# A change to a kernel

A Trainium2 kernel in raw Bass. Each change is traced through the code before it is run; then its result is given, and at the end why.

## The inputs

From the reference program:

~~~python
D_MODEL = 1024
BATCH = 1
SEQ = 512
DEPTH = 2
N_A_LAYERS = DEPTH // 2
N_B_LAYERS = DEPTH - N_A_LAYERS
HEAD_DIM = 64
SB_HEADS = D_MODEL // HEAD_DIM
NSA_HEADS = D_MODEL // HEAD_DIM
NSA_KV_GROUPS = 4
NSA_HPG = NSA_HEADS // NSA_KV_GROUPS
CMP_LEN = 32
CMP_STRIDE = 16
CMP_HIDDEN = 256
SEL_LEN = 64
SEL_TOPK = 16
WINDOW = 512
D_FF = 4 * D_MODEL
ROPE_THETA = 500000.0
ROT_DIM = HEAD_DIM // 4
Q_BLOCK = 128
NORM_EPS = 1e-5
NEG = -1e30
FORCED_SCORE = 1e6
DEPTH_2 = 1
MIX_WIDTH = D_MODEL
SWA_Q_HEADS = 8
SWA_KV_HEADS = 2
SWA_GROUP = SWA_Q_HEADS // SWA_KV_HEADS
WINDOW_2 = 128
BLOCK = 128
DIFF_HEADS = 4
DIFF_VDIM = 2 * HEAD_DIM
SWA_Q_COLS = SWA_Q_HEADS * HEAD_DIM
SWA_KV_COLS = SWA_KV_HEADS * HEAD_DIM
DIFF_QK_COLS = DIFF_HEADS * 2 * HEAD_DIM
DIFF_V_COLS = DIFF_HEADS * DIFF_VDIM
IN_COLS = SWA_Q_COLS + 2 * SWA_KV_COLS + 2 * DIFF_QK_COLS + DIFF_V_COLS
SWA_OUT = SWA_Q_HEADS * HEAD_DIM
DIFF_OUT = DIFF_HEADS * DIFF_VDIM
MEM_LEN = 256
CROSS_HEADS = 4
def setup_inputs(seed=0):
    out = dict(first_inputs(seed))
    for name, value in second_inputs(seed + 1).items():
        if name != "x":
            out[name + "_2"] = value
    return out
def setup_inputs(seed=0):
    import zlib
    import numpy as np
    out = dict(_drawn_inputs(seed))
    spreads = {}
    factors = {'kv_norm': 8.0,
     'nsa_gate_b': 4.53,
     'g_mix_2': 4.641,
     'sinks_2': 8.0,
     'lambda_q1_2': 6.379,
     'lambda_k1_2': 4.569,
     'lambda_k2_2': 4.039,
     'g_diff_2': 5.433,
     'g_cross_2': 8.0,
     'g_mem_2': 8.0,
     'g_mlp_2': 10.011,
     'g_final_2': 8.33}
    for name, (base, spread) in spreads.items():
        noise = np.random.default_rng([zlib.crc32(name.encode()), seed]).standard_normal(out[name].shape)
        drawn = base * np.exp(spread * noise) if base else spread * noise
        out[name] = __import__('jax').numpy.asarray(drawn.astype(out[name].dtype))
    for name, factor in factors.items():
        out[name] = (out[name] * factor).astype(out[name].dtype)
    return out
~~~

## The kernel

This version passes the check below. Parts that the changes do not touch are left out, as marked.

~~~python
import concourse.bass as bass
from concourse import mybir
from concourse.alu_op_type import AluOpType as ALU
from contextlib import ExitStack
import numpy as np
F32 = mybir.dt.float32
F32R = mybir.dt.float32r
I32 = mybir.dt.int32
ACT = mybir.ActivationFunctionType
AXL = mybir.AxisListType
P = 128
S = 512
D = 1024
KT = D // P
QT = S // P
MEM = 256
HD = 64
BLK = 256
CH = 4
NCMP = 31
NCP = 32
EPS = 1e-5
NEG = -1e30
BIG = 3e38
# ... lines 25 to 40 left out
QOFF = {3: 0, 2: 512, 0: 896, 1: 1024}
KOFF = {0: 0, 1: 512, 3: 896, 2: 1024}
CW = 1280
def build_program(nc, dram, out, upto=None):
    b = FIRST
    last_block = NBLK if upto is None else upto
    with ExitStack() as ctx:
        base = [(nc.sbuf_base + 63) // 64 * 64]
        def place(name, shape, dt=F32, at=None):
            size = 4 * int(np.prod(shape[1:]))
            size = (size + 31) // 32 * 32
            if at is None:
                at = base[0]
                base[0] += size
            return nc.alloc_sbuf_tensor_at(name, shape, dt, offset=at)
        def sem(name):
            return ctx.enter_context(nc.semaphore(name))
        KB = 1024
        x = place("x_res", [P, KT, S])
        HOFF = base[0]
# ... lines 61 to 67 left out
        AOFF = base[0]
        base[0] += 48 * KB
        NOFF = base[0]
        nrm = place("nrm", [P, 2, S])
        rstd = place("rstd", [P, S])
        XOFF = base[0]
        v_slc = place("v_slc", [P, QT, 256])
        v_win = place("v_win", [P, QT, 256])
# ... lines 76 to 88 stand in the diff
        sinT = place("sinT", [P, S])
        gain = place("gain", [P, len(GAINS), KT])
        gate_b = place("gate_b", [P, 48])
        sinks = place("sinks", [P, 8])
        nsink = place("nsink", [P, 8])
        cpos = place("cpos", [P, 2, 16])
        w2c = place("w2c", [P, 2, 2, HD])
        anyv = place("anyv", [P, 4])
# ... lines 97 to 100 left out
        stat_max, stat_nm, stat_sum, stat_rc, stat_fac, stat_sink = (small[:, :, k, :] for k in range(6))
# ... lines 102 to 120 left out
        q_rot = place("q_rot", [P, KT, S], at=AOFF + 16 * KB)
        probs = place("probs", [P, 2, CW], at=HOFF)
        probsT = place("probsT", [P, 2, CW], at=HOFF + 10 * KB)
        nq_rot = place("nq_rot", [P, 2, S], at=HOFF + 20 * KB)
        nq_plain = place("nq_plain", [P, 2, S], at=HOFF + 24 * KB)
        nk_slc = place("nk_slc", [P, S], at=HOFF + 28 * KB)
        nk_win = place("nk_win", [P, S], at=HOFF + 30 * KB)
        nv_slc = place("nv_slc", [P, QT, HD], at=NOFF)
# ... lines 129 to 136 stand in the diff
        va = place("va", [P, QT, P], at=AOFF + 26 * KB)
        vd = place("vd", [P, QT, 512], at=AOFF + 28 * KB)
        ka_dup = place("ka_dup", [P, 2, S], at=AOFF + 36 * KB)
        od = place("od", [P, 4, S], at=AOFF + 40 * KB)
        aq_s = place("aq_s", [P, 2, S], at=HOFF + 20 * KB)
        ak_s = place("ak_s", [P, S], at=HOFF + 24 * KB)
        av_s = place("av_s", [P, QT, HD], at=NOFF)
        dq_s = place("dq_s", [P, S], at=HOFF + 26 * KB)
# ... lines 145 to 153 left out
        ps = ctx.enter_context(nc.psum_tensor("ps", [P, 8, S], F32))
        flat = ps[:, :, :].rearrange("p a b -> p (a b)")
        sc = flat[:, 0:3 * S]
        pt = flat[:, 3 * S:6 * S]
# ... lines 158 to 162 left out
        out_stored, shifted, dup_k, dup_a = sem("out_stored"), sem("shifted"), sem("dup_k"), sem("dup_a")
        sq_ready, sq_used, std_ready, rstd_ready = sem("sq_ready"), sem("sq_used"), sem("std_ready"), sem("rstd_ready")
        y_ready, hhi_ready, h_ready, xn_ready = sem("y_ready"), sem("hhi_ready"), sem("h_ready"), sem("xn_ready")
        relu_ready, hid_y, hid_hi, hid_ready = sem("relu_ready"), sem("hid_y"), sem("hid_hi"), sem("hid_ready")
        (b_qk, b_v, z_done, zs_ready, nabs_ready, e_ready, l_ready, sp_ready, cum_done, arg_ready, a_ready, bpv_done,
         bhi_done, blo_done) = (sem("b_" + n) for n in ("qk", "v", "z", "zs", "nabs", "e", "l", "sp", "cum", "arg", "a",
                                                       "pv", "hi", "lo"))
        (st_qk, st_v, s_done, mx_ready, nm_ready, p_ready, esink_ready, den_ready, rc_ready, fac_ready, pn_ready, t_done,
         pt_copied, pv_done, ohi_done, olo_done) = (sem("s_" + n) for n in (
             "qk", "v", "s", "mx", "nm", "p", "esink", "den", "rc", "fac", "pn", "t", "ptc", "pv", "ohi", "olo"))
        b_added, b_hi, b_split, half_ready, cgel, cexp, ccmp, ccmp_done = (sem("c_" + n) for n in (
            "add", "bhi", "bsplit", "half", "gel", "exp", "cmp", "done"))
        rope_mm, rope_a, rope_b, rope_ready = sem("rope_mm"), sem("rope_a"), sem("rope_b"), sem("rope_ready")
        gsum, gexp, g_ready, lam_s, lam_e, consts_ready = sem("gsum"), sem("gexp"), sem("g_ready"), sem("lam_s"), sem("lam_e"), sem("consts_ready")
        trig_v, trig_a = sem("trig_v"), sem("trig_a")
        dsq, dsum, dstd, drstd, dy, dhi, dlo = (sem("d_" + n) for n in ("sq", "sum", "std", "rstd", "y", "hi", "lo"))
        def wait(eng, s, value):
            if not isinstance(value, int) or value > 0:
# ... lines 181 to 186 stand in the diff
        for i, (name, src, n, at, mode) in enumerate([
                ("mix0", x, S, 0, "split"), ("mlp0", x, S, b["mlp0"], "split"), ("kv", x, S, b["kv"], "split"),
                ("mix1", x, S, b["q"], "split"), ("mlp1", x, S, b["mlp1"], "split"), ("final1", x, S, b["in"], "place"),
                ("mix2", x, S, b["in"], "split"), ("mem", mem, MEM, b["ckv"], "split"), ("cross", x, S, b["cq"], "split"),
                ("mlp2", x, S, b["mlp2"], "split"), ("final2", x, S, NBLK, "place")]):
            NORMS[name] = dict(i=i, s=splits, pl=places, src=src, n=n, at=at, mode=mode, g=GAINS.index(name))
            splits += mode == "split"
            places += mode == "place"
        def tensor_norm(pe, name):
            k = NORMS[name]
            wait(pe, std_ready, k["i"])
            wait(pe, tile_free, 4 + 2 * k["at"])
# ... lines 199 to 211 left out
            wait(act, tile_free, 4 + 2 * k["at"])
# ... lines 213 to 221 left out
                wait(act, tile_done, 2 * k["at"])
# ... lines 223 to 277 left out
        def tensor_block_T(pe, blk, par, r_hi, r_lo, n, ready=None, tiles=(0, 1)):
# ... lines 279 to 288 left out
        def tensor_block_N(pe, blk, par, plan):
            pe.wait_ge(split_ready, blk + 1)
            for j, parts in plan:
                pe.wait_ge(tile_free, 2 * blk + j + 1)
                for tt, c0, cn, at in parts:
                    for k in range(KT):
                        mm = three(pe, ps[:, 2 * par + j, at:at + cn], h_hi[:, k, tt * P:tt * P + P],
# ... lines 296 to 302 left out
        def tensor_linear_T(pe, first, n, r_hi, r_lo, tokens=S, ready=None):
# ... lines 304 to 309 left out
        def vector_linear(dve, first, n, evacuate):
            def step(i, u):
                next_split(dve, "vector", first, i, u)
                for j in (0, 1):
                    dve.wait_ge(tile_done, 2 * (first + 2 * i + u) + j + 1)
                    evacuate(i, u, j, 2 * ((first + u) % 2) + j).then_inc(tile_free, 1)
# ... lines 316 to 364 left out
        def vector_mlp(dve, m):
            first = b["mlp%d" % m]
            def body(c):
                for q in range(8):
# ... lines 369 to 371 left out
                    for j in (0, 1):
                        bank = ps[:, 2 * ((first + q) % 2) + j, :]
                        dve.wait_ge(tile_done, 2 * blk + j + 1)
                        if q >= 4:
                            t = 2 * (q - 4) + j
                            dve.tensor_tensor(x[:, t, :], bank, x[:, t, :], ALU.add).then_inc(tile_free, 1)
# ... lines 378 to 381 left out
                        wait(dve, hid_ready, n)
                        dve.scalar_tensor_tensor(out=hid_buf[:, 0, :], in0=bank, scalar=0.0, in1=relu_buf[:, t % 2, :],
                                                 op0=ALU.max, op1=ALU.mult).then_inc(tile_free, 1)
                        dve.wait_ge(tile_free, 2 * blk + j + 5)
                        dve.wait_ge(hid_hi, n + 1)
                        dve.tensor_tensor(o_lo[:, t, :], hid_buf[:, 0, :], f32(o_hi[:, t, :]), ALU.subtract).then_inc(hid_ready, 1)
            chunk_steps(dve, first, body)
        relu_buf = place("relu_buf", [P, 2, S], at=NOFF)
        hid_buf = place("hid_buf", [P, 1, S], at=NOFF + 4 * KB)
# ... lines 391 to 412 stand in the diff
            def z(it, u):
                n = 2 * it + u
                r = slice(HD * u, HD * u + HD)
                pe.wait_ge(b_qk, it + 1)
                wait(pe, zs_ready, n)
                for j in range(QT):
                    mm = pe.matmul(sc[:, KOFF[j]:KOFF[j] + S - P * j], sb_ks[r, P * j:P * j + P], sb_qs[r, P * j:S],
                                   start=True, stop=True)
                mm.then_inc(z_done, 1)
            def cum(it, u):
                n = 2 * it + u
                pe.wait_ge(sp_ready, n + 1)
                wait(pe, arg_ready, n)
                for j in range(QT):
                    for i in range(j, QT):
                        mm = pe.matmul(pt[:, KOFF[j] + P * (i - j):KOFF[j] + S - P * j], upper[:, :] if i == j else ones[:, :],
                                       spl[:, KOFF[i]:KOFF[i] + S - P * i], start=(i == j), stop=(i == QT - 1))
                mm.then_inc(cum_done, 1)
            def pv(it, u):
                n = 2 * it + u
                pe.wait_ge(a_ready, n + 1)
                pe.wait_ge(b_v, it + 1)
                wait(pe, blo_done, n)
                for j in range(QT):
# ... lines 437 to 443 stand in the diff
                act.wait_ge(nabs_ready, n + 1)
                act.activation(soft[:, :], soft[:, :], ACT.Exp).then_inc(e_ready, 1)
                act.wait_ge(e_ready, n + 1)
                act.activation(soft[:, :], soft[:, :], ACT.Ln, bias=1.0).then_inc(l_ready, 1)
            def weights(it, u):
                n = 2 * it + u
                act.wait_ge(arg_ready, n + 1)
                act.activation(stick[:, u, :], stick[:, u, :], ACT.Exp).then_inc(a_ready, 1)
            def high(it, u):
                n = 2 * it + u
# ... lines 454 to 465 stand in the diff
                                                   op0=ALU.mult, op1=ALU.min)
                ins.then_inc(zs_ready, 1)
                dve.wait_ge(zs_ready, n + 1)
                dve.scalar_tensor_tensor(out=soft[:, :], in0=zs[:, u, :], scalar=-1.0, in1=zs[:, u, :], op0=ALU.mult,
                                         op1=ALU.min).then_inc(nabs_ready, 1)
            def argument(it, u):
                n = 2 * it + u
                dve.wait_ge(cum_done, n + 1)
                wait(dve, bpv_done, n - 1)
                dve.tensor_tensor(stick[:, u, :], zs[:, u, :], pt[:, 0:CW], ALU.subtract).then_inc(arg_ready, 1)
            def softplus(it, u):
                n = 2 * it + u
                dve.wait_ge(l_ready, n + 1)
                wait(dve, cum_done, n)
                dve.scalar_tensor_tensor(out=spl[:, :], in0=zs[:, u, :], scalar=0.0, in1=soft[:, :], op0=ALU.max,
                                         op1=ALU.add).then_inc(sp_ready, 1)
            def low(it, u):
                n = 2 * it + u
# ... lines 484 to 502 stand in the diff
        def scores_causal(q, k):
            return [(sc[:, QOFF[t]:QOFF[t] + P * (t + 1)], q[:, P * t:P * t + P], k[:, 0:P * (t + 1)], True, True) for t in range(QT)]
        def turns_causal(par):
            return [(pt[:, KOFF[j] + P * (t - j):KOFF[j] + P * (t - j) + P], probs[:, par, QOFF[t] + P * j:QOFF[t] + P * j + P])
                    for j in range(QT) for t in range(j, QT)]
        def values_causal(o, v, par, first, last):
# ... lines 509 to 537 stand in the diff
        def swa_units():
            units = []
            for g in range(4):
                r = slice(HD * (g % 2), HD * (g % 2) + HD)
                par = g % 2
                o = ps[r, 6 + g % 2, :]
                scores, regions, turns, values = [], [], [], []
                for t in range(QT):
# ... lines 546 to 553 left out
                units.append(dict(par=par, head=g, branch=0, opens=True, closes=True, bank=6 + g % 2, rows=r, scores=scores,
                                  regions=regions, turns=turns, copy=(P, 7 * P), values=values))
            return units
        def diff_units():
            units = []
            for c in range(2):
                r = slice(HD * c, HD * c + HD)
                units.append(dict(par=c, head=0, branch=c, opens=(c == 0), closes=(c == 1), bank=6, rows=slice(0, P),
                                  scores=scores_causal(dq_s[r, :], dk_s[r, :]),
                                  regions=[(t, QOFF[t], P * (t + 1), m_causal[:, S - P * (t + 1):S]) for t in range(QT)],
                                  turns=turns_causal(c), copy=(P, CW),
                                  values=values_causal(ps[:, 6, :], lambda j: dv_s[:, j, :], c, c == 0, c == 1)))
            return units
        def cross_units():
            units = []
            for u in range(2):
                scores, values = [], []
# ... lines 571 to 574 left out
                for mt in range(2):
                    for j in range(2):
                        values.append((ps[:, 6 + mt, :], cv_s[:, j, MEM * u + P * mt:MEM * u + P * mt + P],
                                       probsT[:, u, S * j:S * j + S], j == 0, j == 1))
                units.append(dict(par=u, head=u, branch=0, opens=True, closes=True, bank=None, rows=slice(0, P), scores=scores,
                                  regions=[(t, MEM * t, MEM, None) for t in range(QT)],
                                  turns=[(pt[:, S * j + P * t:S * j + P * t + P], probs[:, u, MEM * t + P * j:MEM * t + P * j + P])
# ... lines 582 to 587 stand in the diff
                                        ("diff", 4, diff_units(), HD ** -0.5), ("cross", 2, cross_units(), MEM ** -0.5)]:
            closes = sum(u["closes"] for u in units)
            ATT[name] = dict(n0=n0, o0=o0, i0=i0, its=its, units=units, scale=scale, closes=closes)
            n0 += its * len(units)
            o0 += its * closes
            i0 += its
        def unit_no(a, it, v):
            return a["n0"] + len(a["units"]) * it + v
        def output_no(a, it, v):
            return a["o0"] + a["closes"] * it + sum(u["closes"] for u in a["units"][:v])
        def tensor_attention(pe, name):
            a = ATT[name]
            U = a["units"]
            def scores(it, v):
                if v == 0:
                    pe.wait_ge(st_qk, a["i0"] + it + 1)
                wait(pe, mx_ready, unit_no(a, it, v))
                for o, l, r, first, last in U[v]["scores"]:
                    mm = pe.matmul(o, l, r, start=first, stop=last)
                mm.then_inc(s_done, 1)
            def turn(it, v):
                pe.wait_ge(pn_ready, unit_no(a, it, v) + 1)
                wait(pe, pt_copied, unit_no(a, it, v))
                for o, i in U[v]["turns"]:
                    mm = pe.transpose(o, i, ident[:, :])
                mm.then_inc(t_done, 1)
            def values(it, v):
                pe.wait_ge(pt_copied, unit_no(a, it, v) + 1)
                if v == 0:
                    pe.wait_ge(st_v, a["i0"] + it + 1)
                if U[v]["opens"]:
                    back = 1 if name in ("nsa", "swa") else 0
                    wait(pe, olo_done, output_no(a, it, v) - back)
# ... lines 621 to 632 stand in the diff
                act.activation(probsT[0:rows, U[v]["par"], 0:width], pt[0:rows, 0:width], ACT.Copy).then_inc(pt_copied, 1)
# ... lines 634 to 639 stand in the diff
                    sk = sinks[:, bass.ds(h, 1)] if not isinstance(h, int) else sinks[:, h:h + 1]
                    for t in range(QT):
                        ins = act.activation(stat_sink[:, par, t:t + 1], stat_nm[:, par, t:t + 1], ACT.Exp, bias=sk)
                for t, at, w, mask in U[v]["regions"]:
                    ins = act.activation(probs[:, par, at:at + w], probs[:, par, at:at + w], ACT.Exp,
                                         bias=stat_nm[:, par, t:t + 1], accum_out=stat_sum[:, par, t:t + 1])
                ins.then_inc(p_ready, 1)
            def high(it, v):
                if not U[v]["closes"]:
                    return
                act.wait_ge(pv_done, unit_no(a, it, v) + 1)
                r = U[v]["rows"]
                if name == "nsa":
                    ins = act.activation(o_hi[r, 2 * it + U[v]["head"] // 2, :], ps[r, U[v]["bank"], :], ACT.Copy)
                elif name == "swa":
                    ins = act.activation(o_hi[r, 2 * it + U[v]["head"] // 2, :], ps[r, U[v]["bank"], :], ACT.Copy)
                elif name == "diff":
                    ins = act.activation(od[:, it, 0:S // 2], ps[:, 6, 0:S // 2], ACT.Copy)
                else:
# ... lines 659 to 665 stand in the diff
            def largest(it, v):
                n = unit_no(a, it, v)
# ... lines 668 to 673 stand in the diff
                        dve.tensor_scalar(probs[:, par, at:at + w], sc[:, at:at + w], a["scale"], None, ALU.mult)
                        ins = dve.tensor_reduce(stat_max[:, par, t:t + 1], sc[:, at:at + w], AXL.X, ALU.max)
                    else:
                        ins = dve.tensor_tensor_reduce(probs[:, par, at:at + w], sc[:, at:at + w], mask, a["scale"], -BIG,
                                                       ALU.add, ALU.max, stat_max[:, par, t:t + 1])
                ins.then_inc(mx_ready, 1)
                dve.wait_ge(mx_ready, n + 1)
                if name == "swa":
                    h = 4 * it + U[v]["head"]
                    sk = nsink[:, bass.ds(h, 1)] if not isinstance(h, int) else nsink[:, h:h + 1]
                    dve.tensor_scalar(stat_nm[:, par, :], stat_max[:, par, :], -1.0, sk, ALU.mult, ALU.min).then_inc(nm_ready, 1)
                else:
                    dve.tensor_scalar(stat_nm[:, par, :], stat_max[:, par, :], -a["scale"] if name == "cross" else -1.0, None,
                                      ALU.mult).then_inc(nm_ready, 1)
# ... lines 688 to 693 stand in the diff
                    dve.tensor_tensor(stat_sum[:, par, :], stat_sum[:, par, :], stat_sink[:, par, :], ALU.add).then_inc(den_ready, 1)
                    dve.wait_ge(den_ready, n - a["n0"] + 1)
                dve.reciprocal(stat_rc[:, par, :], total[:, par, :]).then_inc(rc_ready, 1)
# ... lines 697 to 720 stand in the diff
            def low(it, v):
                if not U[v]["closes"]:
                    return
                r = U[v]["rows"]
                dve.wait_ge(ohi_done, output_no(a, it, v) + 1)
                if name in ("nsa", "swa"):
                    t = 2 * it + U[v]["head"] // 2
                    ins = dve.tensor_tensor(o_lo[r, t, :], ps[r, U[v]["bank"], :], f32(o_hi[r, t, :]), ALU.subtract)
                elif name == "diff":
                    ins = dve.tensor_copy(od[:, it, S // 2:S], ps[:, 6, S // 2:S])
                else:
                    for mt in range(2):
# ... lines 733 to 757 stand in the diff
            pool_attention(pool, "nsa", [(tile_free, 4 + 2 * b["nsa_o"]), (rope_ready, 12), (g_ready, 1), (dup_k, 256), (ccmp_done, 2)],
# ... lines 759 to 765 stand in the diff
                           lambda k: [(av_s[:, :, :], va[:, :, span(HD * k, HD)])])
        def pool_diff(pool):
            pool_attention(pool, "diff", [],
                           lambda h: [(dq_s[:, :], inp[:, 4 + h, :]), (dk_s[:, :], inp[:, 8 + h, :])],
                           lambda h: [(dv_s[:, :, :], vd[:, :, span(P * h, P)])])
# ... lines 771 to 775 left out
        def tensor_rope(pe, name, src, rot, first):
# ... lines 777 to 779 left out
            def tile(i, u):
                wait(pe, rope_b, r0 + 2 * i + u)
                pe.matmul(ps[:, 4 + (r0 + u) % 2, :], rot[:, :], src(2 * i + u), start=True, stop=True).then_inc(rope_mm, 1)
# ... lines 783 to 798 left out
        TC = 4 * NCMP
        def tensor_compress(pe):
            for c in range(2):
                for half in range(2):
# ... lines 803 to 805 left out
                    for j in (0, 1):
                        pe.wait_ge(tile_free, 2 * blk + j + 1)
                        for k in range(KT):
                            w = slice(j * P, j * P + P)
                            r = slice((16 * c + 8 * half + k) * TC, (16 * c + 8 * half + k + 1) * TC)
                            mm = three(pe, ps[:, 2 * (blk % 2) + j, 0:TC], w_hi[:, blk % 2, k, w], w_lo[:, blk % 2, k, w],
                                       bh[:, r], bl[:, r], k == 0, k == KT - 1)
                        mm.then_inc(tile_done, 1)
            pe.wait_ge(cgel, 7)
            for rows in (slice(0, HD), slice(HD, P)):
                for m in range(2):
# ... lines 817 to 833 stand in the diff
                    pool.dma_start(e_cmp[0:HD, c, g, :], src).then_inc(shifted, 16)
                    pool.dma_start(e_cmp[HD:P, c, g, 0:S - 1], src[:, 1:S]).then_inc(shifted, 16)
            pool.wait_ge(shifted, 256)
            for c in range(2):
                wait(pool, b_split, c)
                for g in range(4):
                    e = e_cmp[:, c, g, 0:16 * 32].rearrange("p (n j l) -> p j n l", j=8, l=2)
                    for half in range(2):
                        n = slice(half, half + NCMP)
                        pool.tensor_tensor(b_raw[:, 8 * half:8 * half + 8, g, :], e[:, :, n, 0],
                                           cpos[:, c, 8 * half:8 * half + 8].unsqueeze(2).broadcast_to([P, 8, NCMP]),
                                           ALU.add).then_inc(b_added, 1)
# ... lines 846 to 861 left out
        cexpb = place("cexpb", [P, 4 * TC], at=HOFF + 4 * KB)
        def vector_compress(dve):
            raw = b_raw[:, :, :, :].rearrange("p a b c -> p (a b c)")
            for c in range(2):
                dve.wait_ge(b_hi, c + 1)
                dve.tensor_tensor(bl[:, 16 * TC * c:16 * TC * (c + 1)], raw, f32(bh[:, 16 * TC * c:16 * TC * (c + 1)]),
                                  ALU.subtract).then_inc(b_split, 1)
            for c in range(2):
                for half in range(2):
# ... lines 871 to 873 left out
                    for j in (0, 1):
                        dve.wait_ge(tile_done, 2 * blk + j + 1)
                        bank = ps[:, 2 * (blk % 2) + j, 0:TC]
                        if half == 0:
                            dve.tensor_copy(cpre[:, c, j, :], bank).then_inc(tile_free, 1)
                        else:
                            dve.wait_ge(tile_free, 4 + 2 * blk)
                            dve.tensor_tensor(cpre[:, c, j, :], bank, cpre[:, c, j, :], ALU.add).then_inc(tile_free, 1)
# ... lines 882 to 887 stand in the diff
            dve.wait_ge(cgel, 2)
            dve.tensor_tensor(cexpb[:, :], w, u, ALU.mult).then_inc(cgel, 1)
            dve.wait_ge(cgel, 3)
            dve.tensor_scalar(cexpb[:, :], cexpb[:, :], -2.0 * 0.7978845608028654, EXP_MOST, ALU.mult, ALU.min).then_inc(cgel, 1)
            dve.wait_ge(cexp, 1)
            dve.tensor_scalar(cexpb[:, :], cexpb[:, :], 1.0, None, ALU.add).then_inc(cgel, 1)
# ... lines 894 to 903 stand in the diff
                pe.matmul(ps[:, 5, :], ones[:, :], nrm[:, 0, :], start=True, stop=True).then_inc(dsum, 1)
        def scalar_dnorm(act):
            for h in range(4):
                act.wait_ge(olo_done, ATT["diff"]["o0"] + h + 1)
                wait(act, dhi, h)
                act.activation(nrm[:, 0, :], od[:, h, :], ACT.Square).then_inc(dsq, 1)
                act.wait_ge(dsum, h + 1)
                wait(act, dy, h)
                act.activation(rstd[:, :], ps[:, 5, :], ACT.Sqrt, bias=eps_c[:, 0:1], scale=1.0 / P).then_inc(dstd, 1)
                act.wait_ge(dy, h + 1)
                act.activation(o_hi[:, 4 + h, :], nrm[:, 1, :], ACT.Copy).then_inc(dhi, 1)
        def vector_dnorm(dve):
            for h in range(4):
                dve.wait_ge(dstd, h + 1)
                dve.reciprocal(rstd[:, :], rstd[:, :]).then_inc(drstd, 1)
# ... lines 919 to 993 left out
        def _(sp):
# ... lines 995 to 1007 left out
        def _(pool):
# ... lines 1009 to 1032 left out
        def _(pe):
# ... lines 1034 to 1052 left out
            tensor_block_N(pe, b["gate"], b["gate"] % 2, GATES)
# ... lines 1054 to 1057 left out
            tensor_attention(pe, "nsa")
# ... lines 1059 to 1073 left out
            tensor_attention(pe, "swa")
# ... lines 1075 to 1085 left out
            pe.wait_ge(olo_done, ATT["cross"]["o0"] + 4)
# ... lines 1087 to 1091 left out
        def _(act):
            act.dma_start(x[:, :, :], dram["xT"]).then_inc(x_landed, 16)
            for name, t in CONSTS:
                act.dma_start(full(t), dram[name]).then_inc(const_landed, 16)
            scalar_consts(act)
# ... lines 1097 to 1102 stand in the diff
            scalar_mlp(act, 0)
            if stop("kv"):
                return
            scalar_norm(act, "kv")
            scalar_linear(act, b["kv"], 6)
# ... lines 1108 to 1137 left out
        def _(dve):
# ... lines 1139 to 1264 left out
    rows = lambda a: np.ascontiguousarray(np.broadcast_to(a, (P,) + a.shape))
# ... lines 1266 to 1271 left out
        w2c=np.ascontiguousarray(i["cmp_w2"].reshape(2, 2, P, HD).transpose(2, 0, 1, 3)),
# ... lines 1273 to 1286 left out
~~~

## The check

Each version is built for the chip and then run in the instruction-level simulator with its race detector on. The run must end, and the outputs must be finite and agree with the reference within bounds. A version can fail by a data race, a semaphore race, a deadlock, NaN or inf, wrong values, a read of memory that it has not written, or a refusal by the build. The simulator fills memory that was never written with NaN and refuses most reads of bytes that still belong to an earlier tile. The race detector takes semaphore waits and drains, with what follows from them, as order. Queue order serves between TensorE's matmuls and transposes, except in the row-tile case below; on another engine it does not order a compute instruction's write after an earlier compute instruction's read, whatever the distance. It also counts as data races, when nothing orders them, two engines on one PSUM bank and 32-partition quadrant, reads included; two matmuls from different row tiles of one tiling mode into one bank and quadrant; and two Pool instructions in which different Q7 cores both read or both write the same 16 partitions, the cores being counted from each operand's start partition. A wait on an engine's compute instruction covers its earlier compute instructions. Most reads of SBUF or PSUM bytes last written under another tensor's name are refused, padding included.

## Change 1, to the kernel above

~~~diff
--- before.py
+++ after.py
@@ -76,13 +76,14 @@
         k_cmp = place("k_cmp", [P, 4, NCP])
         v_cmp = place("v_cmp", [P, 4, HD])
         gates = place("gates", [P, QT, 48])
-        m_sb = place("m_sb", [P, S])
+        pcmp = place("pcmp", [P, S])
+        m_sb = place("m_sb", [P, S], at=XOFF)
         m_causal = place("m_causal", [P, S])
         m_swa = place("m_swa", [P, 2 * P])
         m_cmp = place("m_cmp", [P, QT, NCP])
         ident = place("ident", [P, P])
         ones = place("ones", [P, P])
-        upper = place("upper", [P, P])
+        upper = place("upper", [P, P], at=XOFF + 4 * KB)
         rot1 = place("rot1", [P, P])
         rot2 = place("rot2", [P, P])
         cosT = place("cosT", [P, S])
@@ -129,8 +130,11 @@
         nv_win = place("nv_win", [P, QT, HD], at=NOFF + KB)
         nk_cmp = place("nk_cmp", [P, NCP], at=NOFF + 2 * KB)
         nv_cmp = place("nv_cmp", [P, HD], at=NOFF + 2 * KB + 256)
+        cstat = place("cstat", [P, 4, 16], at=NOFF + 2 * KB + 512)
+        cmpT = place("cmpT", [P, S], at=NOFF + 3 * KB)
         cpre = place("cpre", [P, 2, 2, 4 * NCMP], at=HOFF)
         cwork = place("cwork", [P, 2, 2, 4 * NCMP], at=HOFF + 2 * KB)
+        cval = place("cval", [P, 2, 4, 4, NCP], at=HOFF + 6 * KB)
         rope_t = place("rope_t", [P, 2, S], at=NOFF)
         rope_i = place("rope_i", [P, S], I32, at=NOFF)
         inp = place("inp", [P, 13, S], at=AOFF)
@@ -181,6 +185,7 @@
                 eng.wait_ge(s, value)
         def f32(ap):
             return ap.bitcast(F32)
+        print("left", nc.sbuf_usable_end - base[0])
         NORMS = {}
         splits = 0
         places = 0
@@ -391,22 +396,22 @@
         eps_c = place("eps_c", [P, 1])
         assert base[0] <= nc.sbuf_usable_end, (base[0], nc.sbuf_usable_end)
         def pipelined(eng, iterations, units, parts):
-            for v in range(units):
+            most = max(lag for lag, _ in parts)
+            ahead = min(iterations, -(-most // units))
+            def step(it, v):
                 for lag, part in parts:
-                    if v >= lag:
-                        part(0, v - lag)
-            if iterations > 1:
-                with eng.Fori(1, iterations) as it:
+                    back, unit = divmod(v - lag, units)
+                    if not isinstance(it, int) or 0 <= it + back < iterations:
+                        part(it + back, unit)
+            for it in range(ahead):
+                for v in range(units):
+                    step(it, v)
+            if ahead < iterations:
+                with eng.Fori(ahead, iterations) as it:
                     for v in range(units):
-                        for lag, part in parts:
-                            if v >= lag:
-                                part(it, v - lag)
-                            else:
-                                part(it - 1, v - lag + units)
-            for v in range(units, units + max(lag for lag, _ in parts)):
-                for lag, part in parts:
-                    if v - lag < units:
-                        part(iterations - 1, v - lag)
+                        step(it, v)
+            for v in range(most):
+                step(iterations + v // units, v % units)
         SBH = 16
         def tensor_sb(pe):
             pe.wait_ge(tile_free, 4 + 2 * b["sb_o"])
@@ -437,7 +442,7 @@
                     mm = pe.matmul(ps[HD * u:HD * u + HD, 6 + u, P * j:S], sb_vs[:, j, HD * u:HD * u + HD],
                                    stick[:, u, KOFF[j]:KOFF[j] + S - P * j], start=(j == 0), stop=(j == QT - 1))
                 mm.then_inc(bpv_done, 1)
-            pipelined(pe, SBH // 2, 2, [(0, z), (1, cum), (2, pv)])
+            pipelined(pe, SBH // 2, 2, [(0, z), (3, pv), (1, cum)])
         def scalar_sb(act):
             def softplus(it, u):
                 n = 2 * it + u
@@ -454,12 +459,13 @@
                 r = slice(HD * u, HD * u + HD)
                 act.wait_ge(bpv_done, n + 1)
                 act.activation(o_hi[r, it, :], ps[r, 6 + u, :], ACT.Copy).then_inc(bhi_done, 1)
-            pipelined(act, SBH // 2, 2, [(0, softplus), (1, weights), (2, high)])
+            pipelined(act, SBH // 2, 2, [(3, high), (0, softplus), (1, weights)])
         def vector_sb(dve):
             def masked(it, u):
                 n = 2 * it + u
                 dve.wait_ge(z_done, n + 1)
                 wait(dve, sp_ready, n)
+                wait(dve, arg_ready, n - 1)
                 for j in range(QT):
                     c = slice(KOFF[j], KOFF[j] + S - P * j)
                     ins = dve.scalar_tensor_tensor(out=zs[:, u, c], in0=sc[:, c], scalar=HD ** -0.5, in1=m_sb[:, 0:S - P * j],
@@ -484,19 +490,24 @@
                 r = slice(HD * u, HD * u + HD)
                 dve.wait_ge(bhi_done, n + 1)
                 dve.tensor_tensor(o_lo[r, it, :], ps[r, 6 + u, :], f32(o_hi[r, it, :]), ALU.subtract).then_inc(blo_done, 1)
-            pipelined(dve, SBH // 2, 2, [(0, masked), (1, argument), (0, softplus), (2, low)])
+            pipelined(dve, SBH // 2, 2, [(0, masked), (3, low), (0, softplus), (1, argument)])
         def pool_sb(pool):
             pool.wait_ge(tile_free, 4 + 2 * b["sb_o"])
-            def stage(p):
+            def queries_keys(p):
                 wait(pool, z_done, 2 * p)
                 pool.tensor_copy(sb_qs[:, :], sb_qk[:, p, :])
                 pool.tensor_copy(sb_ks[:, :], sb_qk[:, 8 + p, :]).then_inc(b_qk, 1)
+            def pair_values(p):
                 wait(pool, bpv_done, 2 * p)
                 src = sb_v[:, :, bass.ds(P * p, P)] if not isinstance(p, int) else sb_v[:, :, P * p:P * p + P]
                 pool.tensor_copy(sb_vs[:, :, :], src).then_inc(b_v, 1)
-            stage(0)
-            with pool.Fori(1, SBH // 2) as p:
-                stage(p)
+            queries_keys(0)
+            queries_keys(1)
+            pair_values(0)
+            with pool.Fori(2, SBH // 2) as p:
+                queries_keys(p)
+                pair_values(p - 1)
+            pair_values(SBH // 2 - 1)
         CAUSAL_Q = [(t, QOFF[t], P * (t + 1)) for t in range(QT)]
         def heads_of(first_unit, iterations, units):
             return dict(base=first_unit, its=iterations, units=len(units), kinds=units)
@@ -509,29 +520,27 @@
             return [(o[:, P * j:S], v(j), probsT[:, par, KOFF[j]:KOFF[j] + S - P * j], first and j == 0, last and j == QT - 1)
                     for j in range(QT)]
         def nsa_units():
-            units = []
+            def compressed(hh):
+                r = slice(NCP * hh, NCP * hh + NCP)
+                return (ps[HD * (hh % 2):HD * (hh % 2) + HD, 6 + hh % 2, :], nv_cmp[r, :], cmpT[r, :], True, False)
+            units = [dict(par=0, head=0, branch=2, opens=True, closes=False, bank=6, rows=slice(0, HD),
+                          scores=[(sc[:, S * (hh % 2) + 2 * NCP * t + NCP * (hh // 2):S * (hh % 2) + 2 * NCP * t + NCP * (hh // 2) + NCP],
+                                   nq_plain[HD * (hh % 2):HD * (hh % 2) + HD, hh // 2, P * t:P * t + P],
+                                   nk_cmp[HD * (hh % 2):HD * (hh % 2) + HD, :], True, True) for t in range(QT) for hh in range(4)],
+                          turns=[(pt[:, P * t:P * t + P], pcmp[:, P * t:P * t + P]) for t in range(QT)],
+                          values=[compressed(0)])]
             for hh in range(4):
                 r = slice(HD * (hh % 2), HD * (hh % 2) + HD)
                 o = ps[r, 6 + hh % 2, :]
-                for br, (q, k, v) in enumerate([(nq_rot, nk_slc, nv_slc), (nq_rot, nk_win, nv_win), (nq_plain, None, None)]):
-                    n = 3 * hh + br
-                    par = n % 2
-                    unit = dict(par=par, head=hh, branch=br, opens=(br == 0), closes=(br == 2), bank=6 + hh % 2, rows=r)
-                    if br < 2:
-                        unit.update(
-                            scores=scores_causal(q[r, hh // 2, :], k[r, :]),
-                            regions=[(t, QOFF[t], P * (t + 1), m_causal[:, S - P * (t + 1):S]) for t in range(QT)],
-                            turns=turns_causal(par), copy=(P, CW),
-                            values=values_causal(o, lambda j, v=v: v[:, j, :], par, br == 0, False))
-                    else:
-                        unit.update(
-                            scores=[(sc[:, NCP * t:NCP * t + NCP], q[r, hh // 2, P * t:P * t + P], nk_cmp[r, :], True, True)
-                                    for t in range(QT)],
-                            regions=[(t, NCP * t, NCP, m_cmp[:, t, :]) for t in range(QT)],
-                            turns=[(pt[0:NCP, P * t:P * t + P], probs[:, par, NCP * t:NCP * t + NCP]) for t in range(QT)],
-                            copy=(NCP, S),
-                            values=[(o, nv_cmp[0:NCP, :], probsT[0:NCP, par, 0:S], False, True)])
-                    units.append(unit)
+                for br, (k, v) in enumerate([(nk_slc, nv_slc), (nk_win, nv_win)]):
+                    par = len(units) % 2
+                    first = [compressed(hh)] if br == 0 and hh > 0 else []
+                    units.append(dict(
+                        par=par, head=hh, branch=br, opens=(br == 0 and hh > 0), closes=(br == 1), bank=6 + hh % 2, rows=r,
+                        scores=scores_causal(nq_rot[r, hh // 2, :], k[r, :]),
+                        regions=[(t, QOFF[t], P * (t + 1), m_causal[:, S - P * (t + 1):S]) for t in range(QT)],
+                        turns=turns_causal(par), copy=(P, CW),
+                        values=first + values_causal(o, lambda j, v=v: v[:, j, :], par, False, br == 1)))
             return units
         SWQ = {0: 0, 1: 128, 2: 512, 3: 768}
         SWK = {0: 0, 1: 256, 2: 512, 3: 768}
@@ -582,6 +591,42 @@
                                          for j in range(2) for t in range(QT)],
                                   copy=(P, 2 * S), values=values))
             return units
+        grid = lambda ap: ap.rearrange("p (a b c) -> p a b c", a=QT, b=4)
+        rows_of = lambda ap: ap.rearrange("p (a b) -> p a b", b=NCP)
+        cmp4 = lambda ap: ap.rearrange("p (a b) -> p a b", a=QT)
+        def scalar_cmp_copy(act, a, it, n):
+            act.wait_ge(t_done, n + 1)
+            wait(act, pv_done, n - 1)
+            act.activation(cmpT[:, :], pt[:, 0:S], ACT.Copy).then_inc(pt_copied, 1)
+        def scalar_cmp_exp(act, it, n):
+            act.wait_ge(nm_ready, n + 1)
+            act.activation(pcmp[:, :], pcmp[:, :], ACT.Exp, scale=HD ** -0.5).then_inc(p_ready, 1)
+        def vector_cmp_largest(dve, it, n):
+            pc = pcmp[:, :]
+            for odd in (0, 1):
+                s = sc[:, S * odd:S * odd + 8 * NCP].rearrange("p (t h n) -> p t h n", t=QT, h=2)
+                d = pc.rearrange("p (t h o n) -> p t h o n", t=QT, h=2, o=2)[:, :, :, odd, :]
+                ins = dve.tensor_tensor(d, s, m_cmp[:, :, :].unsqueeze(2).broadcast_to([P, QT, 2, NCP]), ALU.add)
+            ins.then_inc(mx_ready, 1)
+            dve.wait_ge(mx_ready, n + 1)
+            dve.tensor_reduce(cstat[:, 0, :], rows_of(pc), AXL.X, ALU.max).then_inc(cs_max, 1)
+            dve.wait_ge(cs_max, it + 1)
+            dve.tensor_tensor(rows_of(pc), rows_of(pc), cstat[:, 0, :].unsqueeze(2).broadcast_to([P, 16, NCP]),
+                              ALU.subtract).then_inc(nm_ready, 1)
+        def vector_cmp_normal(dve, it, n):
+            pc = pcmp[:, :]
+            dve.wait_ge(p_ready, n + 1)
+            dve.tensor_reduce(cstat[:, 1, :], rows_of(pc), AXL.X, ALU.add).then_inc(cs_sum, 1)
+            g = gates[:, :, span(4 * it, 4)]
+            dve.tensor_tensor(cmp4(cstat[:, 2, :]), g, anyv[:, :].unsqueeze(2).broadcast_to([P, QT, 4]), ALU.mult).then_inc(cs_gate, 1)
+            dve.wait_ge(cs_sum, it + 1)
+            dve.reciprocal(cstat[:, 1, :], cstat[:, 1, :]).then_inc(rc_ready, 1)
+            dve.wait_ge(rc_ready, n + 1)
+            dve.wait_ge(cs_gate, it + 1)
+            dve.tensor_tensor(cstat[:, 3, :], cstat[:, 1, :], cstat[:, 2, :], ALU.mult).then_inc(cs_fac, 1)
+            dve.wait_ge(cs_fac, it + 1)
+            dve.tensor_tensor(rows_of(pc), rows_of(pc), cstat[:, 3, :].unsqueeze(2).broadcast_to([P, 16, NCP]),
+                              ALU.mult).then_inc(pn_ready, 1)
         ATT = {}
         n0 = o0 = i0 = 0
         for name, its, units, scale in [("nsa", 4, nsa_units(), HD ** -0.5), ("swa", 2, swa_units(), HD ** -0.5),
@@ -621,12 +666,15 @@
                 for o, l, r, first, last in U[v]["values"]:
                     mm = pe.matmul(o, l, r, start=first, stop=last)
                 mm.then_inc(pv_done, 1)
-            pipelined(pe, a["its"], len(U), [(0, scores), (1, turn), (2, values)])
+            pipelined(pe, a["its"], len(U), [(0, scores), (2, turn), (3, values)])
         def scalar_attention(act, name):
             a = ATT[name]
             U = a["units"]
             def copy(it, v):
                 n = unit_no(a, it, v)
+                if name == "nsa" and v == 0:
+                    scalar_cmp_copy(act, a, it, n)
+                    return
                 rows, width = U[v]["copy"]
                 act.wait_ge(t_done, n + 1)
                 wait(act, pv_done, n - 1)
@@ -634,6 +682,9 @@
             def expo(it, v):
                 n = unit_no(a, it, v)
                 par = U[v]["par"]
+                if name == "nsa" and v == 0:
+                    scalar_cmp_exp(act, it, n)
+                    return
                 act.wait_ge(nm_ready, n + 1)
                 if name == "swa":
                     h = 4 * it + U[v]["head"]
@@ -659,7 +710,7 @@
                     for mt in range(2):
                         ins = act.activation(o_hi[:, 4 * it + 2 * v + mt, :], ps[:, 6 + mt, :], ACT.Copy)
                 ins.then_inc(ohi_done, 1)
-            pipelined(act, a["its"], len(U), [(1, copy), (0, expo), (2, high)])
+            pipelined(act, a["its"], len(U), [(2, copy), (0, expo), (3, high)])
         def vector_attention(dve, name):
             a = ATT[name]
             U = a["units"]
@@ -668,6 +719,9 @@
                 par = U[v]["par"]
                 dve.wait_ge(s_done, n + 1)
                 wait(dve, t_done, n - 1)
+                if name == "nsa" and v == 0:
+                    vector_cmp_largest(dve, it, n)
+                    return
                 dve.sem_inc(begun)
                 for t, at, w, mask in U[v]["regions"]:
                     if mask is None:
@@ -688,6 +742,9 @@
             def normal(it, v):
                 n = unit_no(a, it, v)
                 par = U[v]["par"]
+                if name == "nsa" and v == 0:
+                    vector_cmp_normal(dve, it, n)
+                    return
                 dve.wait_ge(p_ready, n + 1)
                 total = stat_sum
                 if name == "swa":
@@ -697,24 +754,20 @@
                 dve.wait_ge(rc_ready, n + 1)
                 fac = stat_fac
                 if name == "nsa":
-                    order = (1, 2, 0)[U[v]["branch"]]
-                    c = 16 * order + 4 * it + U[v]["head"]
+                    c = 16 * (U[v]["branch"] + 1)
+                    c = c + 4 * it + U[v]["head"]
                     g = gates[:, :, bass.ds(c, 1)] if not isinstance(c, int) else gates[:, :, c:c + 1]
                     dve.tensor_tensor(stat_fac[:, par, :], stat_rc[:, par, :], g.rearrange("p a b -> p (a b)"), ALU.mult).then_inc(fac_ready, 1)
-                    fn = n + 1
+                    fn = 8 * it + v
                 elif name == "diff":
                     dve.tensor_scalar(stat_fac[:, par, :], stat_rc[:, par, :], neglam[:, 0:1] if v == 1 else 1.0, None,
                                       ALU.mult).then_inc(fac_ready, 1)
-                    fn = n - a["n0"] + ATT["swa"]["n0"] + 1
+                    fn = n - a["n0"] + 33
                 else:
                     fac = stat_rc
                     fn = None
                 if fn is not None:
                     dve.wait_ge(fac_ready, fn)
-                if name == "nsa" and U[v]["branch"] == 2:
-                    dve.tensor_tensor(stat_rc[:, par, :], stat_fac[:, par, :], anyv[:, :], ALU.mult).then_inc(den2, 1)
-                    dve.wait_ge(den2, 4 * it + U[v]["head"] + 1)
-                    fac = stat_rc
                 for t, at, w, mask in U[v]["regions"]:
                     ins = dve.tensor_scalar(probs[:, par, at:at + w], probs[:, par, at:at + w], fac[:, par, t:t + 1], None, ALU.mult)
                 ins.then_inc(pn_ready, 1)
@@ -733,25 +786,33 @@
                         t = 4 * it + 2 * v + mt
                         ins = dve.tensor_tensor(o_lo[:, t, :], ps[:, 6 + mt, :], f32(o_hi[:, t, :]), ALU.subtract)
                 ins.then_inc(olo_done, 1)
-            pipelined(dve, a["its"], len(U), [(0, largest), (0, normal), (2, low)])
-        den2 = sem("den2")
+            pipelined(dve, a["its"], len(U), [(0, largest), (1, normal), (3, low)])
+        cs_max, cs_sum, cs_gate, cs_fac = (sem("cs_" + n) for n in ("max", "sum", "gate", "fac"))
         begun = sem("begun")
         def pool_attention(pool, name, first, qk, vals):
             a = ATT[name]
             for s, value in first:
                 pool.wait_ge(s, value)
-            def stage(it):
+            def queries_keys(it):
                 wait(pool, s_done, a["n0"] + len(a["units"]) * it)
                 for d, s in qk(it):
                     ins = pool.tensor_copy(d, s)
                 ins.then_inc(st_qk, 1)
+            def turn_values(it):
                 wait(pool, pv_done, a["n0"] + len(a["units"]) * it)
                 for d, s in vals(it):
                     ins = pool.tensor_copy(d, s)
                 ins.then_inc(st_v, 1)
-            stage(0)
-            with pool.Fori(1, a["its"]) as it:
-                stage(it)
+            late = 1 if len(a["units"]) < 3 else 0
+            for it in range(1 + late):
+                queries_keys(it)
+            turn_values(0)
+            if 1 + late < a["its"]:
+                with pool.Fori(1 + late, a["its"]) as it:
+                    queries_keys(it)
+                    turn_values(it - late)
+            for it in range(a["its"] - late, a["its"]):
+                turn_values(it)
         def span(start, n):
             return bass.ds(start, n) if not isinstance(start, int) else slice(start, start + n)
         def pool_nsa(pool):
@@ -759,7 +820,7 @@
                            lambda g: [(nq_rot[:, :, :], q_rot[:, span(2 * g, 2), :]), (nq_plain[:, :, :], q_plain[:, span(2 * g, 2), :]),
                                       (nk_slc[:, :], k_slc[:, g, :]), (nk_win[:, :], k_win[:, g, :]), (nk_cmp[:, :], k_cmp[:, g, :])],
                            lambda g: [(nv_slc[:, :, :], v_slc[:, :, span(HD * g, HD)]), (nv_win[:, :, :], v_win[:, :, span(HD * g, HD)]),
-                                      (nv_cmp[0:NCP, :], v_cmp[0:NCP, g, :])])
+                                      (nv_cmp[:, :], v_cmp[:, g, :])])
         def pool_swa(pool):
             pool_attention(pool, "swa", [(tile_free, 4 + 2 * b["out"]), (rope_ready, 25), (dup_a, 64)],
                            lambda k: [(aq_s[:, :, :], inp[:, span(2 * k, 2), :]), (ak_s[:, :], ka_dup[:, k, :])],
@@ -817,17 +878,16 @@
                     pe.matmul(ps[rows, 5, 0:TC], w2c[:, 0, m, :], cwork[:, 0, m, :], start=(m == 0), stop=(m == 1))
             for g in range(4):
                 for m in range(2):
-                    mm = pe.matmul(ps[0:NCMP, 6, HD * g:HD * g + HD], cwork[:, 1, m, NCMP * g:NCMP * g + NCMP], w2c[:, 1, m, :],
-                                   start=(m == 0), stop=(m == 1))
+                    mm = pe.matmul(ps[:, 6, HD * g:HD * g + HD], cval[:, m, g, :, :].rearrange("p a b -> p (a b)"),
+                                   w2c[:, 1, m, :], start=(m == 0), stop=(m == 1))
             mm.then_inc(ccmp, 1)
         bh = o_hi[:, :, :].rearrange("p a b -> p (a b)")
         bl = o_lo[:, :, :].rearrange("p a b -> p (a b)")
         def pool_compress(pool):
             pool.wait_ge(tile_free, 4 + 2 * (b["kv"] + 2))
             pool.memset(k_cmp[:, :, :], 0.0).then_inc(half_ready, 1)
-            pool.memset(v_cmp[:, :, :], 0.0).then_inc(half_ready, 1)
             pool.memset(e_cmp[:, :, :, S - 1:S], 0.0).then_inc(half_ready, 1)
-            pool.wait_ge(half_ready, 3)
+            pool.wait_ge(half_ready, 2)
             for c in range(2):
                 for g in range(4):
                     src = kv_nat[HD * (g % 2):HD * (g % 2) + HD, 2 * c + g // 2, :]
@@ -882,6 +942,7 @@
             u = cpre[:, :, :, :].rearrange("p a b c -> p (a b c)")
             w = cwork[:, :, :, :].rearrange("p a b c -> p (a b c)")
             dve.wait_ge(tile_free, 4 + 2 * b["q"])
+            dve.memset(cval[:, :, :, :, NCMP:NCP], 0.0)
             dve.tensor_tensor(w, u, u, ALU.mult).then_inc(cgel, 1)
             dve.wait_ge(cgel, 1)
             dve.tensor_scalar(w, w, 0.044715, 1.0, ALU.mult, ALU.add).then_inc(cgel, 1)
@@ -894,10 +955,16 @@
             dve.wait_ge(cgel, 5)
             dve.reciprocal(cexpb[:, :], cexpb[:, :]).then_inc(cgel, 1)
             dve.wait_ge(cgel, 6)
-            dve.tensor_tensor(w, cexpb[:, :], u, ALU.mult).then_inc(cgel, 1)
+            half = 2 * TC
+            dve.tensor_tensor(w[:, 0:half], cexpb[:, 0:half], u[:, 0:half], ALU.mult)
+            for m in range(2):
+                four = lambda ap: ap[:, half + TC * m:half + TC * (m + 1)].rearrange(
+                    "p (g n) -> p g n", g=4).unsqueeze(2).broadcast_to([P, 4, 4, NCMP])
+                ins = dve.tensor_tensor(cval[:, m, :, :, 0:NCMP], four(cexpb[:, :]), four(u), ALU.mult)
+            ins.then_inc(cgel, 1)
             dve.wait_ge(ccmp, 1)
             dve.tensor_copy(k_cmp[:, :, 0:NCMP], ps[:, 5, 0:TC].rearrange("p (g n) -> p g n", g=4)).then_inc(ccmp_done, 1)
-            dve.tensor_copy(v_cmp[0:NCMP, :, :], ps[0:NCMP, 6, 0:4 * HD].rearrange("p (g n) -> p g n", g=4)).then_inc(ccmp_done, 1)
+            dve.tensor_copy(v_cmp[:, :, :], ps[:, 6, 0:4 * HD].rearrange("p (g n) -> p g n", g=4)).then_inc(ccmp_done, 1)
         def tensor_dnorm(pe):
             for h in range(4):
                 pe.wait_ge(dsq, h + 1)
@@ -1097,6 +1164,7 @@
             scalar_split(act, 0, 0, 0)
             scalar_norm(act, "mix0")
             scalar_linear(act, b["sb_qkv"], 12)
+            act.preload_act_table_set("natural_log_exp_and_others")
             scalar_sb(act)
             scalar_linear(act, b["sb_o"], 4)
             scalar_norm(act, "mlp0")
~~~

### Trace

1. Hunks in order.
   - `pcmp` is new. `m_sb` moves to XOFF and `upper` to XOFF+4 KiB.
   - `cstat`, `cmpT` (NOFF) and `cval` (HOFF+6 KiB) are new. A print is added.
   - `pipelined` is rewritten for lags over several iterations.
   - SB gets lag 3 for `pv`/`high`/`low`, one more `arg_ready` wait and a split pool stage.
   - `nsa_units` has 9 units (was 12), with compressed scores batched in unit 0 by `*_cmp_*` helpers.
   - Attention lags become PE 0/2/3, ACT 2/0/3, DVE 0/1/3. `fn` constants change, `den2` goes, the pool stage is split.
   - `nv_cmp`, `v_cmp` take 128 partitions. The `v_cmp` memset goes and `half_ready` waits for 2.
   - The GELU product goes to `cval`. An activation table preload is added.

2. Placement. `v_slc` is 4·256·4 = 4096 B, so `m_sb` (2048 B) lies in `v_slc` and `upper` (512 B) opens `v_win`. Both are read only in SB and land by DMA at the start; v_slc and v_win are filled from the later kv layer, after sb_o, which needs SB's results. Any other tenants of XOFF would be on left-out lines. The sum of `base[0]` shrinks by 512 B.

3. Scratch.
   - `nv_cmp` ends at NOFF+2560, `cstat` runs 2560–2816, `cmpT` 3072–5120, over `nrm` and `rstd`. The first write follows `s_done`, hence `st_qk`, hence the pool's `rope_ready` 12, so rope and norms are behind it.
   - `cexpb` is 1984 B from HOFF+4096, ending before 6144. `cval` is 2·4·4·32·4 = 4096 B, ending at 10240, where `probsT` starts. Nothing overlaps inside the phase.

4. `pipelined`, SB: most 3, units 2, ahead 2. Step (0,0): v−lag = −3 gives back −2, skipped. Step (1,1): unit 0. Loop 2..7: n−3 is at least 1. Epilogue n = 16,17,18 gives pv(13),(14),(15) and cum(15) once. Each unit runs once.

5. Does SB deadlock? At step n PE does z(n), pv(n−3), cum(n−1).
   - z(n) needs zs_ready n, from DVE step n−1. pv(n−3) needs a_ready n−2, from ACT step n−2, and blo_done n−3, from DVE step n−1.
   - DVE `softplus(n)` needs cum_done n, PE step n, whose cum needs only sp_ready n and arg_ready n−1, both from DVE step n−1.
   - `low(n-3)` needs ACT high(n−3), which needs pv(n−3). PE reaches that before cum.
   - `argument(n-1)` overwrites stick of n−3 under bpv_done n−2. `zs[:, u]` is reused under the new arg_ready n−1. No cycle.

6. SB pool. queries_keys(1) waits z_done 2, then pair_values(0) serves pv(0) at step 3. p=2: z_done 4 comes at step 3 before values are needed; pair_values(1) waits bpv_done 2, from step 4, whose z(4) already has b_qk 3. The last, pair_values(7), waits bpv_done 14, before pv(14). Clean.

7. Attention, generic unit n. PE: scores(n), turn(n−2), values(n−3).
   - `largest(n)` waits t_done n−1: turn(n−2), needing pn_ready n−1 from DVE step n−1.
   - `normal(n-1)` needs p_ready n from ACT step n−1. copy(n−2) needs pv_done n−3, from step n−1. Cross values(m) need all earlier lows; low(m−1) is at step m+2, values(m) at m+3.
   - Pool diff: qk(1) after s_done 2, tv(0), then qk(2) at s_done 4, tv(1) at pv_done 2. Cross skips the loop and ends with tv(1). Progress everywhere.

8. Parity with nine units. par runs 0,1,0,…,0, so v=8 and next v=0 share 0; but v=0 uses `pcmp`/`cmpT`. n=10 has par 1, last used by 7; n=11 has par 0, last used by 8, and waits t_done 10. At nsa→swa, n=35 and 36 both have par 0, and the `t_done` wait of `largest(36)` reaches only 35. DVE's low(35) has already waited ohi_done, which follows pv_done 36; ACT's high(35) likewise protects probsT.

9. Compressed scores. Heads 0,2 (rows 0–63) write bank 0; heads 1,3 (rows 64–127) write bank 1, column 64t+32(hh//2). The two row tiles never share a bank. The next scores wait mx_ready. `d` as (t h o n) puts head 2h+o at 32·hh, so the transpose puts head hh on partitions 32hh. That matches `cmpT[r]` and the replicated `nv_cmp[r]`.

10. Values. compressed(0) opens bank 6 rows 0–63 with start=True; v1 and v2 add. compressed(1) opens bank 7 rows 64–127 in v3. olo waits: v0 has 4it−1 (head 2 of the previous trip), v3 4it, v5 4it+1: each the bank's last owner. K=32 at row 96 is a legal start in the Trainium skill's "TensorE: Matmul & The Clock Gate", which allows 0/32/64/96. compressed(0) and (2), different row tiles in one bank, are separated by those waits. `cmpT` is rewritten under pv_done n−1, covering v=7's read.

11. Counts. fac_ready: v=1..8 gives 8it+v; nsa total 32, swa none, so diff's first is 33. rc_ready, mx, nm, p and pn each rise once in v0. cs_* rise once per trip. Gates: compressed, selected, window columns were 0, 16, 32 by order; 16·(branch+1) keeps 16 and 32, and v0 takes 4it..4it+3 at column group 0.

12. cmp arithmetic. (s+m) minus row max, then Exp with scale 0.125. Fully masked rows give 1s, sum 32, and `anyv` gates them. DVE's in-place steps are each preceded by cs_max, cs_sum, rc_ready, cs_gate or cs_fac waits. Patterns have at most three free dimensions.

13. `cval`. Columns 0–30 come from `four`, [P,4,4,31]; column 31 from the memset, whose 2·4·4 strides 512,128,32 collapse to one step of 32. The memset has no increment, but cgel 7 on a later DVE instruction covers it. M=128 writes all partitions of bank 6, so `v_cmp[:, :, :]` is fully written and its memset is not needed. `cwork[:, 0]` is still written. Pool now makes two half_ready increments and waits 2; any other waiter is on left-out lines.

14. Table preload: the set has exp and ln by the skill's "ScalarE: Activation LUTs". It writes no tensor; the printed lines do not show the builder method itself.

15. Weighing. No printed step fails. Residual risks are the builder's view of the five-dimensional memset, the preload call and hidden users of XOFF or half_ready. The riskiest new access is `cmpT` held across units up to v=7, closed by `wait(act, pv_done, n - 1)`. The forecast is a pass.

Verdict before the run: it passes the check (chance of passing: 77 in 100).

### Result

The version passed the check.

## Why change 1 passed

A near version deadlocked:

~~~text
DeadlockException: Deadlock detected!
simulate(): machine quiescent with 19 timeline(s) still parked — deadlock:
  Core 0: DVE waits for an instruction of its own.
  The program has branches, so an instruction said to be still to come may never run.
  Core 0: DVE is stuck at I-9734 (TensorTensor, kernel.py:760): s_rc (Sem148) is 1 and must be >= 2. DVE I-9750 (Reciprocal, kernel.p
~~~

From that version to this one:

~~~diff
--- before.py
+++ after.py
@@ -621,6 +621,6 @@
             dve.tensor_tensor(cmp4(cstat[:, 2, :]), g, anyv[:, :].unsqueeze(2).broadcast_to([P, QT, 4]), ALU.mult).then_inc(cs_gate, 1)
             dve.wait_ge(cs_sum, it + 1)
-            dve.reciprocal(cstat[:, 1, :], cstat[:, 1, :]).then_inc(cs_rc, 1)
-            dve.wait_ge(cs_rc, it + 1)
+            dve.reciprocal(cstat[:, 1, :], cstat[:, 1, :]).then_inc(rc_ready, 1)
+            dve.wait_ge(rc_ready, n + 1)
             dve.wait_ge(cs_gate, it + 1)
             dve.tensor_tensor(cstat[:, 3, :], cstat[:, 1, :], cstat[:, 2, :], ALU.mult).then_inc(cs_fac, 1)
@@ -788,5 +788,5 @@
                 ins.then_inc(olo_done, 1)
             pipelined(dve, a["its"], len(U), [(0, largest), (1, normal), (3, low)])
-        cs_max, cs_sum, cs_gate, cs_rc, cs_fac = (sem("cs_" + n) for n in ("max", "sum", "gate", "rc", "fac"))
+        cs_max, cs_sum, cs_gate, cs_fac = (sem("cs_" + n) for n in ("max", "sum", "gate", "fac"))
         begun = sem("begun")
         def pool_attention(pool, name, first, qk, vals):
~~~

The easiest place to break the change is the count on `rc_ready`. Every generic unit waits on a number that runs over all units: `dve.wait_ge(rc_ready, n + 1)` in `normal`. Unit 0 of each group now returns early through `vector_cmp_normal`, so it skips the generic reciprocal. The count stays whole only because the helper's own line ends in `.then_inc(rc_ready, 1)`, followed by `dve.wait_ge(rc_ready, n + 1)`.

The near version sent that increment to `cs_rc` instead. Unit 0 then passed on `cs_rc`. Unit 1 has n = 1: its own reciprocal raised `rc_ready` to 1 and it waited for 2. The message says this: `s_rc (Sem148) is 1 and must be >= 2`, with DVE stuck before a TensorTensor, likely the `stat_fac` product, and a Reciprocal of DVE's own still to come. That later reciprocal sits behind the wait on the same in-order queue.

The rule comes from the code: a semaphore awaited by a global unit number must rise once in every unit. `fac_ready` does not rise in unit 0, and its waits were renumbered to match: `fn = 8 * it + v`, then `n - a["n0"] + 33` for diff, after 4·8 = 32 increments.

The trace in hindsight. The forecast was right. Step 11 decided it: it states that `rc_ready` rises once in v0 and recounts `fac_ready` as 8it+v, 32 in total, 33 for diff's first. It gives the `rc_ready` count in one clause and does not run unit 1's wait for 2.

Steps 2 and 13 leave any other tenants of XOFF and other waiters on `half_ready` to left-out lines, and step 14 rests on an unprinted builder method. The pass settles for this check the doubts about XOFF, `half_ready`, the memset pattern and the preload. A chip run is not run.

To carry over. When one unit of a pipeline gets its own helper with an early return, list every semaphore the skipped path raised, and check that each either still rises once in the helper or has its later waits renumbered.
